# A change to a kernel

A Trainium2 kernel in raw Bass. Each change is traced through the code before it is run; then its result is given, and at the end why.

## The inputs

From the reference program:

~~~python
D_MODEL = 1024
BATCH = 1
SEQ = 256
DEPTH = 1
N_HEADS = 8
N_KV_HEADS = 2
HEAD_DIM = 64
WINDOW = 128
BLOCK = 128
ATTN_Q = N_HEADS * HEAD_DIM
ATTN_KV = N_KV_HEADS * HEAD_DIM
N_BUCKETS = 32
MAX_EXACT = N_BUCKETS // 2
MAX_DISTANCE = 128
GM_WIDTH = 512
GM_GROUPS = 4
GM_GROUP_DIM = GM_WIDTH // GM_GROUPS
GM_CHUNK = 128
IN_WIDTH = ATTN_Q + 2 * ATTN_KV + 2 * GM_WIDTH + 2 * D_MODEL
N_GROUPS = 4
EXPERTS_PER_GROUP = 8
N_EXPERTS = N_GROUPS * EXPERTS_PER_GROUP
TOP_K = 2
D_EXPERT = 512
MOE_BLOCK = 128
EPS = 1e-6
NEG = -1e30
DEPTH_2 = 2
CHUNK = 64
CONV_CH = 512
CONV_WIDTH = 3
GLA_HEADS = 4
GLA_DK = 64
GLA_DV = 128
GLA_KW = GLA_HEADS * GLA_DK
GLA_VW = GLA_HEADS * GLA_DV
GATE_RANK = 16
GATE_NORMALIZER = 16.0
GATE_LOG_MIN = -1.0
MIX_WIDTH = CONV_CH + GLA_VW
IN_WIDTH_2 = 3 * CONV_CH + 2 * GLA_KW + 2 * GLA_VW + GATE_RANK
D_FF = 2816
N_EXPERTS_2 = 8
D_FF_EXPERT = 2816
N_DENSE = (DEPTH_2 + 1) // 2
N_MOE = DEPTH_2 // 2
LN_EPS = 1e-5
RMS_EPS = 1e-6
def setup_inputs(seed=0):
    out = dict(first_inputs(seed))
    for name, value in second_inputs(seed + 1).items():
        if name != "x":
            out[name + "_2"] = value
    return out
def setup_inputs(seed=0):
    import zlib
    import numpy as np
    out = dict(_drawn_inputs(seed))
    spreads = {}
    factors = {'sinks': 4.456,
     'gm_ln_g': 3.038,
     'gm_ln_b': 2.764,
     'b_router_g': 8.0,
     'b_router_e': 3.885,
     'gk_b_2': 7.548,
     'gla_norm_w_2': 5.591}
    for name, (base, spread) in spreads.items():
        noise = np.random.default_rng([zlib.crc32(name.encode()), seed]).standard_normal(out[name].shape)
        drawn = base * np.exp(spread * noise) if base else spread * noise
        out[name] = jnp.asarray(drawn.astype(out[name].dtype))
    for name, factor in factors.items():
        out[name] = (out[name] * factor).astype(out[name].dtype)
    return out
~~~

## The kernel

This version passes the check below. Parts that the changes do not touch are left out, as marked.

~~~python
from contextlib import ExitStack
import math
import numpy as np
import concourse.bass as bass
from concourse import mybir
F32 = mybir.dt.float32
I32 = mybir.dt.int32
ALU = mybir.AluOpType
ACT = mybir.ActivationFunctionType
AX = mybir.AxisListType.X
P = 128
HALF = 64
D = 1024
KD = D // P
T = 256
TT = T // P
CH = 512
SLOTS = 6
SLOT = KD * CH
FU = 256
# ... lines 21 to 28 left out
NE1 = NG * EG
F1 = 512
NE2 = 8
# ... lines 32 to 43 stand in the diff
SH1, SC1, G1, SH2, SC2, G2 = range(6)
SQ, SK, SV, SGU, SGV, SGA, SGB = 0, 512, 640, 768, 1280, 1792, 2816
# ... lines 46 to 52 left out
class Count:
    def __init__(self, sem):
        self.sem, self.n = sem, 0
class Ring:
    def __init__(self):
        self.seq, self.loads = 0, [0] * SLOTS
    def take(self, dmas):
        i, s = self.seq, self.seq % SLOTS
        self.seq += 1
        self.loads[s] += 16 * dmas
        return s, self.loads[s], (i - SLOTS + 1 if i >= SLOTS else None)
    def loop(self, n, body):
        base, loads = self.seq, list(self.loads)
        per = 16 * (body // SLOTS)
        self.seq += n * body
        self.loads = [v + per * n for v in self.loads]
        def at(r, j):
            s = (base + j) % SLOTS
            return s, r * per + (loads[s] + 16 * (j // SLOTS + 1)), r * body + (base + j - SLOTS + 1)
        return at
def build(nc, a, out):
    with ExitStack() as ctx:
        def sb(name, shape, dt=F32):
            return ctx.enter_context(nc.sbuf_tensor(name, shape, dt))
        def sem(name):
            return ctx.enter_context(nc.semaphore(name))
        ring = sb("ring", [P, SLOTS, SLOT])
# ... lines 80 to 103 left out
        stat = sb("stat", [P, 128])
# ... lines 105 to 108 left out
        combine = sb("combine", [P, TT, NE1 + EPG1])
        slot_of = sb("slot_of", [P, TT, NE1 + EPG1])
        chosen_by = sb("chosen_by", [P, TT, NE1])
        fits = sb("fits", [P, 2], I32)
        iota = sb("iota", [P, SL])
# ... lines 114 to 172 left out
        silu_g = view(0, 2, 2 * T)
        hid = view(1024, 2, 4 * T)
        h_tok = view(3072, TT, D)
        xT = view(5120, KD, SL)
        y_slot = view(6144, D)
        pick = view(7168, TT, SL)
        pickw = view(7424, TT, SL)
        pickT = view(7680, TT, P)
        yT = view(7936, KD, CAP2)
        ada_w = view(3072, 2, KD, CH)
        ada_part = view(11264, 2, CH)
# ... lines 184 to 189 stand in the diff
              for ph in ("moe1", "ffn", "moe2")]
        ada_step, ada_cols, cleared = (sem(s) for s in ("ada_step", "ada_cols", "cleared"))
        ada_full = [sem(f"ada_full{i}") for i in range(2)]
        got_x, got_vec, got_pos, got_spatial, got_router, got_rows = (
            sem(s) for s in ("got_x", "got_vec", "got_pos", "got_spatial", "got_router", "got_rows"))
        got_layer, got_gains = sem("got_layer"), sem("got_gains")
        stored = sem("stored")
        consts_step, first_consts, bias_started, consts_ready = (
            sem(s) for s in ("consts_step", "first_consts", "bias_started", "consts_ready"))
        dist_ready, bias_pool, pool_step = sem("dist_ready"), sem("bias_pool"), sem("pool_step")
        act_step = sem("act_step")
# ... lines 201 to 204 left out
        S = {s: Count(sem(s)) for s in names}
        H = {s: c.sem for s, c in S.items()}
        silu_c, exps_done, sink_exp, gk_e, gk_l, router_exp = (
            sem(s) for s in ("silu_c", "exps_done", "sink_exp", "gk_e", "gk_l", "router_exp"))
        block = ctx.enter_context(nc.Block())
        def chunk_k(w, c0, c1):
            return w.rearrange("(k p) n -> p k n", p=P)[:, :, c0:c1]
        def slot(s, kt, cols):
            return ring[:, s, 0:kt * cols].rearrange("p (k n) -> p k n", k=kt)
# ... lines 214 to 223 stand in the diff
        A_MIX = [A_FIRST + 12 * layer for layer in range(2)]
        W_OUT_CUTS = [(0, 512), (512, 1024)]
        @block.sync
        def _(sp):
            r = Ring()
            def load(parts):
                s, _, free = r.take(len(parts))
                if free is not None:
                    sp.wait_ge(ring_free, free)
# ... lines 233 to 238 left out
            def load_chunks(w, c0, c1):
                for c in range(c0, c1):
                    load([chunk_k(w, c * CH, (c + 1) * CH)])
            def load_ada2(c0, c1):
                load_chunks(a["ada_w_2"][0], c0, c1)
            def load_at(at, i, j, src):
                s, _, free = at(i, j)
                kt, n = src.shape[1], src.shape[2]
# ... lines 247 to 255 stand in the diff
            sp.wait_ge(got_spatial, 32)
            load_chunks(a["w_ada"][0], 1, 4)
            w = a["w_in"][0]
            s, _, free = r.take(8)
            assert free is None
# ... lines 261 to 287 left out
            for layer in range(2):
# ... lines 289 to 292 left out
                if layer == 0:
# ... lines 294 to 296 left out
                    def load_chunk(c):
                        if c < 2:
                            sp.wait_ge(H["mix_ready"], 2)
                        else:
                            sp.wait_ge(ada_step, KD * (c - 1))
                        sp.dma_start(ada_w[:, c % 2, :, :], chunk_k(a["ada_w_2"][1], c * CH, (c + 1) * CH))\
                          .then_inc(ada_full[c % 2], 16)
                    for u, n in enumerate(W2):
# ... lines 305 to 308 left out
                            load_chunk(2 * u - 2)
                            load_chunk(2 * u - 1)
# ... lines 311 to 325 stand in the diff
        @block.gpsimd
        def _(pool):
# ... lines 328 to 417 left out
        def _(act):
# ... lines 419 to 438 left out
            act.activation(csT[:, 1, :], colA[:, 72:80], ACT.Silu).then_inc(silu_c, 1)
# ... lines 440 to 495 left out
            def dense_silu(q, i, per):
                for j in range(per):
                    act.wait_ge(q["gate_full"], i * per + (j + 1))
                    act.activation(silu_g[:, j % 2, :], ps[:, 4, :], ACT.Silu).then_inc(q["silu_done"], 1)
            def slot_silu(q, i, per, j, n):
                act.wait_ge(q["gate_full"], i * per + (j + 1))
                act.activation(silu_g[:, j % 2, 0:n], ps[:, 6, 0:n], ACT.Silu).then_inc(q["silu_done"], 1)
            def first_experts():
# ... lines 504 to 506 left out
                with act.If(flag == 1):
                    with act.Fori(0, NE1 // 2) as i:
                        for a_ in range(2):
                            slot_silu(q, i, 2, a_, F1 // P * CAP1)
                with act.Else():
                    with act.Fori(0, NE1 // 2) as i:
                        dense_silu(q, i, 2 * F1 // FU)
            def second_experts():
                q = PH[2]
                act.wait_ge(H["fits_ready"], 2)
# ... lines 517 to 524 stand in the diff
            def tokens():
                for t in range(TT):
                    for half in range(2):
# ... lines 528 to 538 left out
            for layer in range(2):
# ... lines 540 to 552 left out
                for t in range(TT):
                    bank = group()
                    act.activation(sg_tok[:, t, :], ps[:, bank, :], ACT.Silu).then_inc(a_free, 1)
# ... lines 556 to 571 left out
        def _(dve):
            nv, nf = [0], [0]
            def step(ins, name="dve_step", wait=True):
                c = S[name]
                c.n += 1
                ins.then_inc(c.sem, 1)
                if wait:
                    dve.wait_ge(c.sem, c.n)
# ... lines 580 to 891 left out
            def slots(layer, ne, cap, extra):
# ... lines 893 to 896 left out
                else:
                    step(dve.memset(ps[:, 4:6, 0:4 * CAP2], 0.0), wait=False)
                b = group()
                step(dve.memset(slot_of[:, :, ne:ne + extra], -1.0), wait=False)
                step(dve.memset(combine[:, :, ne:ne + extra], 0.0))
                place = slot_of[:, :, 0:ne]
# ... lines 903 to 911 left out
            def ada_sums(c):
# ... lines 913 to 915 left out
                part = ada_part[:, c % 2, :]
                for k in range(KD):
# ... lines 918 to 920 left out
                    else:
                        ins = dve.scalar_tensor_tensor(out=part, in0=src, scalar=csT[:, 1, k:k + 1],
                                                       in1=part, op0=ALU.mult, op1=ALU.add)
                    ins.then_inc(ada_step, 1)
                    dve.wait_ge(ada_step, KD * c + k + 1)
            def dense_product(q, i, per, j, unit, h):
                dve.wait_ge(q["silu_done"], i * per + (j + 1))
                dve.wait_ge(q["up_full"], i * per + (j + 1))
# ... lines 929 to 935 stand in the diff
                        ins = dve.scalar_tensor_tensor(out=dst, in0=ps[:, 2 * t + half, :], scalar=weight(t),
                                                       in1=dst, op0=ALU.mult, op1=ALU.add)
                ins.then_inc(q["y_free"], 1)
                dve.wait_ge(q["y_free"], e + 1)
            def weight_of(e):
                return lambda t: combine[:, t, bass.ds(e, 1)]
# ... lines 942 to 944 left out
            def side_free(q, banks, ins, i, k):
                ins.then_inc(q["side_free"], 1)
                dve.wait_ge(q["side_free"], i * len(banks) + (len(banks) + k + 1))
            def build_picks(q, g, epg, cap):
                for a_ in range(epg):
                    for t in range(TT):
                        place = slot_of[:, t, bass.ds(g * epg + a_, 1)]
                        weight = combine[:, t, bass.ds(g * epg + a_, 1)]
                        dve.tensor_scalar(pickw[:, t, a_ * cap:(a_ + 1) * cap], iota[:, 0:cap], place, weight,
                                          ALU.is_equal, ALU.mult)
                        ins = dve.tensor_scalar(pick[:, t, a_ * cap:(a_ + 1) * cap], iota[:, 0:cap], place, None,
                                                ALU.is_equal)
                ins.then_inc(q["pick_ready"], 1)
            def dispatched(q, banks, i, k, width):
                for c in range(2):
                    b = side(q, banks, i, k + c)
                    side_free(q, banks, dve.tensor_copy(xT[:, 4 * c:4 * c + 4, 0:width],
                                                        ps[:, b, 0:4 * width].rearrange("p (a b) -> p a b", a=4)), i, k + c)
# ... lines 963 to 972 left out
            def slot_product(q, i, per, j, n):
                dve.wait_ge(q["silu_done"], i * per + (j + 1))
                dve.wait_ge(q["up_full"], i * per + (j + 1))
                dve.tensor_tensor(hid[:, j % 2, 0:n], silu_g[:, j % 2, 0:n], ps[:, 7, 0:n], ALU.mult)\
                   .then_inc(q["hid_ready"], 1)
            def first_slots(q, cap):
                width = EPG1 * cap
                build_picks(q, 0, EPG1, cap)
                dve.memset(stat[:, 126:127], 0.0).then_inc(q["side_free"], 5)
                dispatched(q, SIDE1, -1, 5, width)
                dve.memset(stat[:, 127:128], 0.0).then_inc(q["y_free"], 1)
                with dve.Fori(0, NE1 // 2) as i:
# ... lines 985 to 990 left out
                    dve.wait_ge(ring_free, i * 6 + (MOE1_SEQ + 6))
                    for half in range(2):
                        ins = dve.tensor_copy(y_slot[0:width, half * CH:(half + 1) * CH], ps[0:width, 4 + half, :])
                    ins.then_inc(q["y_free"], 1)
                combined(q, SIDE1, NE1 // 2, 0)
            def first_all(q):
                per = 2 * F1 // FU
                with dve.Fori(0, NE1 // 2) as i:
# ... lines 999 to 1026 stand in the diff
                    ins.then_inc(q["y_free"], 1)
                    dve.wait_ge(q["y_free"], i * 2 + 2)
                    dve.memset(ps[:, 4:6, 0:4 * cap], 0.0).then_inc(q["y_free"], 1)
                slotted(NE2)
                combined(q, SIDE2, NE2, 2)
            def second_all(q):
# ... lines 1033 to 1039 stand in the diff
                    first_slots(PH[0], CAP1)
                with dve.Else():
                    first_all(PH[0])
# ... lines 1043 to 1060 left out
            for layer in range(2):
# ... lines 1062 to 1174 left out
                if layer == 0:
# ... lines 1176 to 1183 left out
                    for t in range(TT):
                        for half in range(2):
                            dve.wait_ge(PH[1]["y_full"], 2 * t + half + 1)
# ... lines 1187 to 1190 left out
                    dve.memset(stat[:, 122:123], 0.0).then_inc(PH[1]["y_free"], 1)
                else:
# ... lines 1193 to 1216 left out
                    layer_norm(D, x, LN_EPS)
                    gain_x()
                    step(dve.memset(stat[:, 121:122], 0.0), "x_ready")
        @block.tensor
        def _(pe):
# ... lines 1222 to 1244 stand in the diff
                nv[0] += 1
                return (nv[0] - 1) % 4
# ... lines 1247 to 1251 left out
            def take(dmas=1):
                s, full, _ = r.take(dmas)
                pe.wait_ge(ring_full[s], full)
                return s
# ... lines 1256 to 1300 left out
            def feature_major(w, rhs, tiles, bank, cols=lambda f: f * P, kt=KD, m=P):
                for i, f in enumerate(tiles):
                    for k in range(kt):
                        last = mm(ps[0:m, bank, i * T:(i + 1) * T], w[:, k, cols(f):cols(f) + m], rhs(k),
                                         start=(k == 0), stop=(k == kt - 1))
                return last
# ... lines 1307 to 1311 left out
            def h_rhs(k):
# ... lines 1313 to 1324 left out
            for g in range(2):
                feature_major(slot(s, KD, CH), h_rhs, (2 * g, 2 * g + 1), gv_()).then_inc(v_full, 1)
# ... lines 1327 to 1334 left out
            for g in range(2):
                feature_major(slot(s, KD, CH), h_rhs, (2 * g, 2 * g + 1), ga_()).then_inc(a_full, 1)
            free()
            s = take()
            for t in range(TT):
                token_major(h_lhs, slot(s, KD, CH), t, 0, CH, ga_()).then_inc(a_full, 1)
            free()
            for part in range(2):
                ada_chunks(0, 4)
                for c in range(2):
                    s = take()
                    for g in range(2):
                        feature_major(slot(s, KD, CH), h_rhs, (2 * g, 2 * g + 1), ga_()).then_inc(a_full, 1)
# ... lines 1348 to 1371 left out
            for g in range(4):
                feature_major(slot(s, 4, D), lambda k: guT[:, k, :], (2 * g, 2 * g + 1), gv_(), kt=4).then_inc(v_full, 1)
# ... lines 1374 to 1396 left out
            for g in range(4):
                feature_major(slot(s, 4, D), lambda k: yaT[:, k, :], (2 * g, 2 * g + 1), gv_(), kt=4).then_inc(v_full, 1)
# ... lines 1399 to 1412 left out
            def router(w, n):
                bank = gv_()
                for t in range(TT):
# ... lines 1416 to 1440 stand in the diff
                    last = mm(ps[:, 6, 4 * c + f:4 * c + f + 1], ada_part[:, c % 2, f * P:(f + 1) * P], ones[:, 0:1],
                              start=True, stop=True)
                last.then_inc(ada_cols, 1)
            def full_at(at, i, j):
                s, full, _ = at(i, j)
                pe.wait_ge(ring_full[s], full)
                return s
            def first_all(q, at):
                per = 2 * F1 // FU
# ... lines 1450 to 1470 stand in the diff
                used = same[-1] + n if same else max(j for j in range(k, n) if banks[j] == banks[k])
                pe.wait_ge(q["side_free"], i * n + (used + 1))
                return banks[k]
            def dispatch(q, banks, i, k, picks, width):
                pe.wait_ge(q["pick_ready"], picks)
                for c in range(2):
                    bank = side(q, banks, i, k + c)
                    for kt in range(4):
                        for t in range(TT):
                            last = mm(ps[:, bank, kt * width:(kt + 1) * width],
                                      h_tok[:, t, (4 * c + kt) * P:(4 * c + kt + 1) * P], pick[:, t, 0:width],
                                      start=(t == 0), stop=(t == TT - 1))
                    last.then_inc(q["side_full"], 1)
            def first_dispatch(q, banks, k, width):
                pe.wait_ge(q["pick_ready"], 1)
# ... lines 1486 to 1492 left out
            def combine_(q, banks, i, k, width):
                for c in range(4):
                    t, half = c // 2, c % 2
                    mm(ps[:, side(q, banks, i, k + c), :], pickT[0:width, t, :], y_slot[0:width, half * CH:(half + 1) * CH],
                       start=True, stop=True).then_inc(q["side_full"], 1)
            def weights_turned(q, banks, i, k, width):
                bank = side(q, banks, i, k)
                for t in range(TT):
                    last = tr(ps[0:width, bank, t * P:(t + 1) * P], pickw[:, t, 0:width], ident[:, :])
                last.then_inc(q["side_full"], 1)
# ... lines 1503 to 1510 left out
            def gate_in(q, s, n, i, per, j, cap, at):
                if j:
                    pe.wait_ge(q["silu_done"], i * per + j)
                by_halves(s, n, 6, cap, at).then_inc(q["gate_full"], 1)
                free()
            def up_in(q, s, n, i, per, j, cap, at):
                if j:
                    pe.wait_ge(q["hid_ready"], i * per + j)
                by_halves(s, n, 7, cap, at).then_inc(q["up_full"], 1)
            def first_slots(q, at, cap):
                width, kf = EPG1 * cap, F1 // P
                first_dispatch(q, SIDE1, 5, width)
                with pe.Fori(0, NE1 // 2) as i:
                    pe.wait_ge(q["side_free"], i * 7 + 7)
                    gate_in(q, full_at(at, i, 0), F1, i, 2, 0, cap, 0)
                    up_in(q, full_at(at, i, 1), F1, i, 2, 0, cap, 0)
                    pe.wait_ge(q["y_free"], i + 1)
# ... lines 1528 to 1535 left out
                    pe.wait_ge(q["hid_ready"], i * 2 + 2)
                    for half in range(2):
                        for f in range(kf):
                            for a_ in range(2):
                                last = mm(ps[a_ * cap:(a_ + 1) * cap, 4 + half, :], hid[:, a_, f * cap:(f + 1) * cap],
                                          slot(rows[a_], kf, D)[:, f, half * CH:(half + 1) * CH],
                                          start=(f == 0), stop=(f == kf - 1))
                    last.then_inc(ring_free, 2)
# ... lines 1544 to 1562 stand in the diff
                        bank = side(q, SIDE2, i, half)
                        for j in range(4):
# ... lines 1565 to 1587 stand in the diff
                pe.wait_ge(q["side_free"], 9 * (NE2 + 1) + 6)
            def settled():
                assert not owed[0]
                pe.wait_ge(v_free, nv[0])
                pe.wait_ge(a_free, na[0])
            def first_experts():
                assert r.seq == MOE1_SEQ
                at = r.loop(NE1 // 2, 6)
                settled()
                flag = pe.value_load(fits[0:1, 0:1], min_val=0, max_val=1)
                with pe.If(flag == 1):
                    first_slots(PH[0], at, CAP1)
                with pe.Else():
# ... lines 1601 to 1613 stand in the diff
                        bank = ga_()
                        for j in range(4):
                            last = tr(ps[:, bank, j * P:(j + 1) * P], hT[:, 4 * half + j, t * P:(t + 1) * P], ident[:, :])
# ... lines 1617 to 1630 left out
            for layer in range(2):
# ... lines 1632 to 1634 left out
                feature_major(glow_w, h_rhs, (0,), gv_(), cols=lambda f: 0, m=16).then_inc(v_full, 1)
                def features():
                    s = take()
                    for g in range(2):
                        feature_major(slot(s, KD, CH), h_rhs, (2 * g, 2 * g + 1), gv_()).then_inc(v_full, 1)
# ... lines 1640 to 1642 left out
                for g in range(2):
                    feature_major(w, h_rhs, (2 * g, 2 * g + 1), gv_()).then_inc(v_full, 1)
# ... lines 1645 to 1667 left out
                for t in range(TT):
                    token_major(h_lhs, slot(s, KD, CH), t, 0, CH, gv_()).then_inc(v_full, 1)
# ... lines 1670 to 1691 left out
                for par in range(2):
                    base, bank = DK * par, gv_()
                    for t in range(TT):
                        for f in range(2):
                            at = (2 * t + f) * P
                            hd = 2 * f + par
                            last = mm(ps[:, bank, at:at + DV], scT[:, par, 2 * t + f, :],
                                      v2[:, t, hd * DV:(hd + 1) * DV], start=True, stop=False,
                                      skip_group_check=True)
                            for c in (2 * t, 2 * t + 1):
# ... lines 1702 to 1704 left out
                                last = mm(ps[ob:ob + CK, bank, at:at + DV],
                                          q2T[base:base + DK, f, c * CK:(c + 1) * CK],
                                          state[base:base + DK, c - 1, f, :], start=False, stop=True,
                                          skip_group_check=True)
                    last.then_inc(v_full, 1)
                s = take()
                for t in range(TT):
                    token_major(h_lhs, slot(s, KD, CH), t, 0, CH, ga_()).then_inc(a_full, 1)
# ... lines 1713 to 1735 left out
                if layer == 0:
# ... lines 1737 to 1739 left out
                    assert r.seq == FFN_SEQ
                    last_u = len(W2) - 1
                    before = [(), (0,), (2,), (4, 5), (6, 7), (8, 9)]
                    behind = [(), (1,), (3,), (), (), (10,)]
                    for u, n in enumerate(W2):
# ... lines 1745 to 1755 stand in the diff
                        for half in range(2):
                            for u in (last_u - 1, last_u):
                                kf = W2[u] // P
                                for f in range(kf):
                                    last = mm(ps[:, 2 * t + half, :], hid[:, u % 2, f * T + t * P:f * T + (t + 1) * P],
                                              slot(rows[u % 2], kf, D)[:, f, half * CH:(half + 1) * CH],
                                              start=False, stop=(u == last_u and f == kf - 1))
                            last.then_inc(PH[1]["y_full"], 1)
                    free(2)
                    ada_columns(11)
                    pe.wait_ge(PH[1]["y_free"], 1)
# ... lines 1767 to 1791 left out
~~~

## The check

Each version is built for the chip and then run in the instruction-level simulator with its race detector on. The run must end, and the outputs must be finite and agree with the reference within bounds. A version can fail by a data race, a semaphore race, a deadlock, NaN or inf, wrong values, a read of memory that it has not written, or a refusal by the build. The simulator fills memory that was never written with NaN and refuses most reads of bytes that still belong to an earlier tile.

## Change 1, to the kernel above

~~~diff
--- before.py
+++ after.py
@@ -32,12 +32,17 @@
 F2 = 2816
 W2 = [min(CH, F2 - c) for c in range(0, F2, CH)]
 S2 = F2 // FU
+UNITS = F2 // CH
+TAIL = F2 - UNITS * CH
+PIECES = 4
+FREES = 2 * PIECES + 1
 SL = 128
-CAP1, CAP2 = 64, 96
+CAP1, CAP2 = 64, 80
 EPG1, EPG2 = SL // CAP1, SL // CAP2
 ADA_CHUNKS = 6 * D // CH
 SIDE1 = (0, 1, 2, 3, 0, 1, 2)
 SIDE2 = (0, 1, 2, 3, 0, 1, 2, 3, 0)
+UP_BANKS = (7, 3)
 GH, DK, DV, CK = 4, 64, 128, 64
 GK_DIV, GK_MIN = 16.0, -1.0
 ALPHA = 4.0 ** 0.25
@@ -184,6 +189,11 @@
         ps = ctx.enter_context(nc.psum_tensor("ps", [P, 8, CH], F32))
         ring_full = [sem(f"ring_full{i}") for i in range(SLOTS)]
         ring_free = sem("ring_free")
+        gate_piece = [sem(f"gate_piece{i}") for i in range(PIECES)]
+        up_block = sem("up_block")
+        down_piece = [sem(f"down_piece{i}") for i in range(PIECES)]
+        tail_full = {n: sem(f"tail_{n}") for n in ("gate", "up", "down")}
+        unit_free, tail_free = sem("unit_free"), sem("tail_free")
         v_full, v_free, a_full, a_free = sem("v_full"), sem("v_free"), sem("a_full"), sem("a_free")
         PH = [{n: sem(f"{n}_{ph}") for n in ("gate_full", "up_full", "silu_done", "hid_ready", "y_free", "y_full",
                                              "side_full", "side_free", "pick_ready")}
@@ -214,10 +224,13 @@
         MOE1_SEQ = ADA_CHUNKS + 8 + 4 + 10
         FFN_SEQ = MOE1_SEQ + 3 * NE1 + 2 + 8
         MOE2_SEQ = FFN_SEQ + 3 * len(W2) + 8
-        def gate_at(u):
-            return 3 * u - 1 if u else 0
-        def down_at(u):
-            return min(3 * u + 4, 3 * len(W2) - 1)
+        def moe2_slot(j):
+            return (MOE2_SEQ + j) % SLOTS
+        gate_w, up_w = slot(moe2_slot(0), KD, CH), slot(moe2_slot(1), KD, CH)
+        down_w = slot(moe2_slot(2), CH // P, D)
+        tail_gate_w = ring[:, moe2_slot(3), 0:KD * TAIL].rearrange("p (k n) -> p k n", k=KD)
+        tail_up_w = ring[:, moe2_slot(3), KD * TAIL:2 * KD * TAIL].rearrange("p (k n) -> p k n", k=KD)
+        tail_down_w = slot(moe2_slot(4), TAIL // P, D)
         C_IN2 = [(1536, 2048), (0, 512), (2048, 2560), (512, 1024), (1024, 1536), (2560, 3072)]
         A_FIRST = 2 + 12 + 2 + 4
         A_HT = [16, A_FIRST + 24]
@@ -247,9 +260,9 @@
                 sp.wait_ge(ring_free, free)
                 sp.dma_start(slot(s, kt, n), src).then_inc(ring_full[s], 16)
             def expert_cols(w, e, c0, n):
-                return w[bass.ds(e, 1), :, c0:c0 + n].rearrange("o (k p) n -> p (o k) n", p=P)
+                return w[bass.ds(e, 1), :, bass.ds(c0, n)].rearrange("o (k p) n -> p (o k) n", p=P)
             def expert_rows(w, e, c0, n):
-                return w[bass.ds(e, 1), c0:c0 + n, :].rearrange("o (k p) n -> p (o k) n", p=P)
+                return w[bass.ds(e, 1), bass.ds(c0, n), :].rearrange("o (k p) n -> p (o k) n", p=P)
             load_chunks(a["w_ada"][0], 0, 1)
             sp.wait_ge(got_vec, 112)
             sp.wait_ge(got_pos, 64)
@@ -311,15 +324,41 @@
                     load_ffn_down(len(W2) - 1)
                     load_chunk(10)
                     load_chunk(11)
-            at = r.loop(NE2, 3 * len(W2))
-            with sp.Fori(0, NE2) as e:
-                for u, n in enumerate(W2):
-                    load_at(at, e, gate_at(u), expert_cols(a["moe_w_gate_2"][0], e, u * CH, n))
-                    load_at(at, e, gate_at(u) + 1, expert_cols(a["moe_w_up_2"][0], e, u * CH, n))
-                    if u:
-                        load_at(at, e, down_at(u - 1), expert_rows(a["moe_w_down_2"][0], e, (u - 1) * CH, W2[u - 1]))
-                u = len(W2) - 1
-                load_at(at, e, down_at(u), expert_rows(a["moe_w_down_2"][0], e, u * CH, W2[u]))
+            assert r.seq == MOE2_SEQ
+            wg, wu, wd = a["moe_w_gate_2"][0], a["moe_w_up_2"][0], a["moe_w_down_2"][0]
+            KP = KD // PIECES
+            def load_unit(e, c0, waits):
+                gate, up, down = expert_cols(wg, e, c0, CH), expert_cols(wu, e, c0, CH), expert_rows(wd, e, c0, CH)
+                for p in range(PIECES):
+                    sp.wait_ge(*waits(p))
+                    sp.dma_start(gate_w[:, KP * p:KP * (p + 1), :], gate[:, KP * p:KP * (p + 1), :])\
+                      .then_inc(gate_piece[p], 16)
+                sp.wait_ge(*waits(PIECES))
+                for p in range(PIECES):
+                    sp.dma_start(up_w[:, KP * p:KP * (p + 1), :], up[:, KP * p:KP * (p + 1), :])\
+                      .then_inc(up_block, 16)
+                for f in range(PIECES):
+                    sp.wait_ge(*waits(PIECES + 1 + f))
+                    sp.dma_start(down_w[:, f:f + 1, :], down[:, f:f + 1, :]).then_inc(down_piece[f], 16)
+            def load_tail(e, waits):
+                c0 = UNITS * CH
+                sp.wait_ge(*waits[0])
+                sp.dma_start(tail_gate_w, expert_cols(wg, e, c0, TAIL)).then_inc(tail_full["gate"], 16)
+                sp.wait_ge(*waits[1])
+                sp.dma_start(tail_up_w, expert_cols(wu, e, c0, TAIL)).then_inc(tail_full["up"], 16)
+                sp.wait_ge(*waits[2])
+                sp.dma_start(tail_down_w, expert_rows(wd, e, c0, TAIL)).then_inc(tail_full["down"], 16)
+            first = MOE2_SEQ - SLOTS + 1
+            load_unit(0, 0, lambda j: (ring_free, first + max(0, j - PIECES + 1 if j <= PIECES else 2)))
+            load_tail(0, [(ring_free, first + 3), (ring_free, first + 3), (ring_free, first + 4)])
+            def more_units(e):
+                with sp.Fori(0, UNITS - 1) as u:
+                    load_unit(e, u * CH + CH, lambda j: (unit_free, e * (FREES * UNITS) + u * FREES + (j + 1)))
+            with sp.Fori(0, NE2 - 1) as e:
+                more_units(e)
+                load_tail(e + 1, [(tail_free, e * 2 + 1), (tail_free, e * 2 + 2), (PH[2]["y_full"], e + 1)])
+                load_unit(e + 1, 0, lambda j: (unit_free, e * (FREES * UNITS) + (FREES * (UNITS - 1) + j + 1)))
+            more_units(NE2 - 1)
             sp.wait_ge(H["x_ready"], 1)
             sp.dma_start(out[0].rearrange("(t p) d -> p t d", p=P), x[:, :, :]).then_inc(stored, 16)
             sp.wait_ge(stored, 16)
@@ -517,8 +556,13 @@
                 flag = act.value_load(fits[0:1, 1:2], min_val=0, max_val=1)
                 with act.If(flag == 1):
                     with act.Fori(0, NE2) as i:
-                        for u, n in enumerate(W2):
-                            slot_silu(q, i, len(W2), u, n // P * CAP2)
+                        with act.Fori(0, UNITS) as u:
+                            act.wait_ge(q["gate_full"], i * (UNITS + 1) + u + 1)
+                            act.activation(silu_g[:, 0, 0:CH // P * CAP2], ps[:, 6, 0:CH // P * CAP2], ACT.Silu)\
+                               .then_inc(q["silu_done"], 1)
+                        act.wait_ge(q["gate_full"], i * (UNITS + 1) + (UNITS + 1))
+                        act.activation(silu_g[:, 0, 0:TAIL // P * CAP2], ps[:, 6, 0:TAIL // P * CAP2], ACT.Silu)\
+                           .then_inc(q["silu_done"], 1)
                 with act.Else():
                     with act.Fori(0, NE2) as i:
                         dense_silu(q, i, S2)
@@ -929,7 +973,7 @@
                 dve.tensor_tensor(hid[:, unit % 2, h * 2 * T:(h + 1) * 2 * T], silu_g[:, j % 2, :], ps[:, 5, :], ALU.mult)\
                    .then_inc(q["hid_ready"], 1)
             def dense_sum(q, downs, e, weight):
-                dve.wait_ge(ring_free, downs)
+                dve.wait_ge(*downs)
                 for t in range(TT):
                     for half in range(2):
                         dst = tok[:, t, half * CH:(half + 1) * CH]
@@ -999,28 +1043,48 @@
                     for j in range(per):
                         dense_product(q, i, per, j, j // 2, j % 2)
                     for a_ in range(2):
-                        dense_sum(q, i * 6 + (MOE1_SEQ + 5 + a_), i * 2 + a_, weight_of(i * 2 + a_))
+                        dense_sum(q, (ring_free, i * 6 + (MOE1_SEQ + 5 + a_)), i * 2 + a_, weight_of(i * 2 + a_))
             def second_slots(q, cap):
-                units = len(W2)
-                build_picks(q, 0, 1, cap)
-                dve.memset(stat[:, 126:127], 0.0).then_inc(q["side_free"], 7)
-                dispatched(q, SIDE2, -1, 7, cap)
-                dve.memset(stat[:, 127:128], 0.0).then_inc(q["y_free"], 1)
+                halves = 2 * UNITS + 1
+                def place_of(g):
+                    return [slot_of[:, t, bass.ds(g, 1)] for t in range(TT)]
+                def build_pick(g):
+                    for t, place in enumerate(place_of(g)):
+                        ins = dve.tensor_scalar(pick[:, t, 0:cap], iota[:, 0:cap], place, None, ALU.is_equal)
+                    ins.then_inc(q["pick_ready"], 1)
+                def build_pickw(g):
+                    for t, place in enumerate(place_of(g)):
+                        ins = dve.tensor_scalar(pickw[:, t, 0:cap], iota[:, 0:cap], place, combine[:, t, bass.ds(g, 1)],
+                                                ALU.is_equal, ALU.mult)
+                    ins.then_inc(q["pick_ready"], 1)
+                def product(unit, part, c0, n, bank):
+                    dve.wait_ge(q["silu_done"], unit)
+                    dve.wait_ge(q["up_full"], part)
+                    dve.tensor_tensor(hid[:, 0, c0:c0 + n], silu_g[:, 0, c0:c0 + n], ps[:, bank, c0:c0 + n], ALU.mult)\
+                       .then_inc(q["hid_ready"], 1)
                 def slotted(i):
                     for half in range(2):
                         b = side(q, SIDE2, i, half)
                         side_free(q, SIDE2, dve.tensor_copy(y_slot[0:cap, half * CH:(half + 1) * CH], ps[0:cap, b, :]),
                                   i, half)
+                build_pick(0)
+                build_pickw(0)
+                dve.memset(stat[:, 126:127], 0.0).then_inc(q["side_free"], 7)
+                dispatched(q, SIDE2, -1, 7, cap)
+                dve.memset(stat[:, 127:128], 0.0).then_inc(q["y_free"], 1)
                 with dve.Fori(0, NE2) as i:
+                    build_pick(i + 1)
+                    with dve.Fori(0, UNITS) as u:
+                        for h in range(2):
+                            product(i * (UNITS + 1) + u + 1, i * halves + u * 2 + (h + 1), h * 2 * cap, 2 * cap,
+                                    UP_BANKS[h])
                     slotted(i)
-                    slot_product(q, i, units, 0, W2[0] // P * cap)
+                    product(i * (UNITS + 1) + (UNITS + 1), i * halves + halves, 0, TAIL // P * cap, UP_BANKS[0])
                     combined(q, SIDE2, i, 2)
                     picked(q, SIDE2, i, 6, cap)
-                    build_picks(q, i + 1, 1, cap)
-                    for u in range(1, units):
-                        slot_product(q, i, units, u, W2[u] // P * cap)
+                    build_pickw(i + 1)
                     dispatched(q, SIDE2, i, 7, cap)
-                    dve.wait_ge(ring_free, i * (3 * units) + (MOE2_SEQ + 3 * units))
+                    dve.wait_ge(q["y_full"], i + 1)
                     for half in range(2):
                         ins = dve.tensor_copy(yT[:, 4 * half:4 * half + 4, :],
                                               ps[:, 4 + half, 0:4 * cap].rearrange("p (a b) -> p a b", a=4))
@@ -1033,7 +1097,7 @@
                 with dve.Fori(0, NE2) as i:
                     for j in range(S2):
                         dense_product(q, i, S2, j, j // 2, j % 2)
-                    dense_sum(q, i * (3 * len(W2)) + (MOE2_SEQ + 3 * len(W2)), i, weight_of(i))
+                    dense_sum(q, (q["y_full"], i + 1), i, weight_of(i))
             def first_experts():
                 flag = dve.value_load(fits[0:1, 0:1], min_val=0, max_val=1)
                 with dve.If(flag == 1):
@@ -1222,23 +1286,24 @@
             r = Ring()
             nv, na = [0], [0]
             owed = [0]
+            owed_to = [ring_free]
             def mm(*args, **kw):
                 ins = pe.matmul(*args, **kw)
                 if owed[0]:
-                    ins.then_inc(ring_free, owed[0])
+                    ins.then_inc(owed_to[0], owed[0])
                     owed[0] = 0
                     return None
                 return ins
             def tr(*args):
                 ins = pe.transpose(*args)
                 if owed[0]:
-                    ins.then_inc(ring_free, owed[0])
+                    ins.then_inc(owed_to[0], owed[0])
                     owed[0] = 0
                     return None
                 return ins
-            def free(n=1):
+            def free(n=1, to=ring_free):
                 assert not owed[0]
-                owed[0] = n
+                owed[0], owed_to[0] = n, to
             def gv_():
                 if nv[0] >= 4:
                     pe.wait_ge(v_free, nv[0] - 3)
@@ -1416,25 +1481,24 @@
                     last = token_major(h_lhs, w, t, 0, n, bank, at=t * n)
                 last.then_inc(v_full, 1)
             router(w_router, 36)
-            def dense_in(q, gate_s, up_s, n, i, per, j):
+            def dense_in(q, gate, up, n, i, per, j):
                 for h in range(n // FU):
                     if j + h:
                         pe.wait_ge(q["silu_done"], i * per + (j + h))
-                    feature_major(slot(gate_s, KD, n), h_rhs, (2 * h, 2 * h + 1), 4).then_inc(q["gate_full"], 1)
+                    feature_major(gate, h_rhs, (2 * h, 2 * h + 1), 4).then_inc(q["gate_full"], 1)
                     if j + h:
                         pe.wait_ge(q["hid_ready"], i * per + (j + h))
-                    feature_major(slot(up_s, KD, n), h_rhs, (2 * h, 2 * h + 1), 5).then_inc(q["up_full"], 1)
-                free(2)
-            def dense_down(q, s, n, i, per, j, unit, opens, closes):
+                    feature_major(up, h_rhs, (2 * h, 2 * h + 1), 5).then_inc(q["up_full"], 1)
+            def dense_down(q, w, n, i, per, j, unit, opens, closes):
                 for h in range(n // FU):
                     pe.wait_ge(q["hid_ready"], i * per + (j + h + 1))
                     for t in range(TT):
                         for half in range(2):
                             for f in (2 * h, 2 * h + 1):
                                 last = mm(ps[:, 2 * t + half, :], hid[:, unit % 2, f * T + t * P:f * T + (t + 1) * P],
-                                          slot(s, n // P, D)[:, f, half * CH:(half + 1) * CH],
+                                          w[:, f, half * CH:(half + 1) * CH],
                                           start=(opens and f == 0), stop=(closes and f == n // P - 1))
-                last.then_inc(ring_free, 1)
+                return last
             def ada_columns(c):
                 pe.wait_ge(ada_step, KD * (c + 1))
                 for f in range(4):
@@ -1450,21 +1514,32 @@
                 with pe.Fori(0, NE1 // 2) as i:
                     for a_ in range(2):
                         gate_s = full_at(at, i, 2 * a_)
-                        dense_in(q, gate_s, full_at(at, i, 2 * a_ + 1), F1, i, per, 2 * a_)
-                    dense_down(q, full_at(at, i, 4), F1, i, per, 0, 0, True, True)
-                    s = full_at(at, i, 5)
+                        up_s = full_at(at, i, 2 * a_ + 1)
+                        dense_in(q, slot(gate_s, KD, F1), slot(up_s, KD, F1), F1, i, per, 2 * a_)
+                        free(2)
+                    w = slot(full_at(at, i, 4), F1 // P, D)
+                    dense_down(q, w, F1, i, per, 0, 0, True, True).then_inc(ring_free, 1)
+                    w = slot(full_at(at, i, 5), F1 // P, D)
                     pe.wait_ge(q["y_free"], i * 2 + 1)
-                    dense_down(q, s, F1, i, per, 2, 1, True, True)
+                    dense_down(q, w, F1, i, per, 2, 1, True, True).then_inc(ring_free, 1)
                 pe.wait_ge(q["y_free"], NE1)
-            def second_all(q, at):
-                last_u = len(W2) - 1
+            def unit_ready(sems, n, dmas=1):
+                for s in sems:
+                    pe.wait_ge(s, n * (16 * dmas) + 16 * dmas)
+            def second_all(q):
                 with pe.Fori(0, NE2) as i:
-                    for u, n in enumerate(W2):
-                        gate_s = full_at(at, i, gate_at(u))
-                        dense_in(q, gate_s, full_at(at, i, gate_at(u) + 1), n, i, S2, 2 * u)
-                        if u:
-                            dense_down(q, full_at(at, i, down_at(u - 1)), W2[u - 1], i, S2, 2 * u - 2, u - 1, u == 1, False)
-                    dense_down(q, full_at(at, i, down_at(last_u)), W2[last_u], i, S2, 2 * last_u, last_u, False, True)
+                    for u in range(UNITS):
+                        unit_ready(gate_piece, i * UNITS + u)
+                        unit_ready([up_block], i * UNITS + u, PIECES)
+                        dense_in(q, gate_w, up_w, CH, i, S2, 2 * u)
+                        free(PIECES + 1, unit_free)
+                        unit_ready(down_piece, i * UNITS + u)
+                        dense_down(q, down_w, CH, i, S2, 2 * u, u, u == 0, False).then_inc(unit_free, PIECES)
+                    unit_ready([tail_full["gate"], tail_full["up"]], i)
+                    dense_in(q, tail_gate_w, tail_up_w, TAIL, i, S2, 2 * UNITS)
+                    free(2, tail_free)
+                    unit_ready([tail_full["down"]], i)
+                    dense_down(q, tail_down_w, TAIL, i, S2, 2 * UNITS, UNITS, False, True).then_inc(q["y_full"], 1)
                 pe.wait_ge(q["y_free"], NE2)
             def side(q, banks, i, k):
                 n, same = len(banks), [j for j in range(k) if banks[j] == banks[k]]
@@ -1544,19 +1619,49 @@
                 pe.wait_ge(q["y_free"], NE1 // 2 + 1)
                 combine_(q, SIDE1, NE1 // 2, 0, width)
                 pe.wait_ge(q["side_free"], 7 * (NE1 // 2 + 1) + 4)
-            def second_slots(q, at, cap):
-                units = len(W2)
-                def down(i, u):
-                    s, kf = full_at(at, i, down_at(u)), W2[u] // P
-                    pe.wait_ge(q["hid_ready"], i * units + (u + 1))
+            def second_slots(q, cap):
+                halves = 2 * UNITS + 1
+                def by_rows(n, k):
+                    for f in range(CH // P):
+                        for c in range(2):
+                            last = mm(ps[c * HALF:(c + 1) * HALF, 6, f * cap:(f + 1) * cap],
+                                      gate_w[:, k, f * P + c * HALF:f * P + (c + 1) * HALF], xT[:, k, 0:cap],
+                                      start=(k == 0 and f == 0), stop=(k == KD - 1),
+                                      skip_group_check=True)
+                    return last
+                def by_tiles(w, bank, tiles):
+                    for f in tiles:
+                        for k in range(KD):
+                            for c in range(2):
+                                last = mm(ps[c * HALF:(c + 1) * HALF, bank, f * cap:(f + 1) * cap],
+                                          w[:, k, f * P + c * HALF:f * P + (c + 1) * HALF], xT[:, k, 0:cap],
+                                          start=(k == 0), stop=(k == KD - 1))
+                    return last
+                def down(w, f, stop):
                     for dt in range(KD):
-                        for f in range(kf):
-                            for c in range(2):
-                                last = mm(ps[c * HALF:(c + 1) * HALF, 4 + dt // 4, (dt % 4) * cap:(dt % 4 + 1) * cap],
-                                          slot(s, kf, D)[:, f, dt * P + c * HALF:dt * P + (c + 1) * HALF],
-                                          hid[:, u % 2, f * cap:(f + 1) * cap], start=False,
-                                          stop=(u == units - 1 and f == kf - 1), skip_group_check=True)
-                    last.then_inc(ring_free, 1)
+                        for c in range(2):
+                            last = mm(ps[c * HALF:(c + 1) * HALF, 4 + dt // 4, (dt % 4) * cap:(dt % 4 + 1) * cap],
+                                      w[:, f, dt * P + c * HALF:dt * P + (c + 1) * HALF],
+                                      hid[:, 0, f * cap:(f + 1) * cap], start=False, stop=stop, skip_group_check=True)
+                    return last
+                def unit(i, u):
+                    n = i * UNITS + u
+                    for p in range(PIECES):
+                        unit_ready([gate_piece[p]], n)
+                        for k in range(KD // PIECES * p, KD // PIECES * (p + 1)):
+                            last = by_rows(n, k)
+                        last.then_inc(unit_free if p < PIECES - 1 else q["gate_full"], 1)
+                    free(1, unit_free)
+                    unit_ready([up_block], n, PIECES)
+                    for h in range(2):
+                        by_tiles(up_w, UP_BANKS[h], (2 * h, 2 * h + 1)).then_inc(q["up_full"], 1)
+                    free(1, unit_free)
+                    pe.wait_ge(q["y_free"], i * 2 + 1)
+                    for f in range(PIECES):
+                        unit_ready([down_piece[f]], n)
+                        if f % 2 == 0:
+                            pe.wait_ge(q["hid_ready"], i * halves + u * 2 + (f // 2 + 1))
+                        down(down_w, f, False).then_inc(unit_free, 1)
                 def turned(i):
                     pe.wait_ge(q["y_free"], i * 2 + 1)
                     for half in range(2):
@@ -1565,23 +1670,27 @@
                             last = tr(ps[0:cap, bank, j * P:(j + 1) * P], yT[:, 4 * half + j, :], ident[:, :])
                         last.then_inc(q["side_full"], 1)
                 first_dispatch(q, SIDE2, 7, cap)
-                for i in range(NE2):
+                with pe.Fori(0, NE2) as i:
                     pe.wait_ge(q["side_free"], i * 9 + 9)
-                    for u, n in enumerate(W2):
-                        gate_in(q, full_at(at, i, gate_at(u)), n, i, units, u, cap, 0)
-                        if u == 0:
-                            turned(i)
-                        up_in(q, full_at(at, i, gate_at(u) + 1), n, i, units, u, cap, 0)
-                        if u == 0:
-                            pe.wait_ge(q["side_free"], i * 9 + 11)
-                            combine_(q, SIDE2, i, 2, cap)
-                            free()
-                            weights_turned(q, SIDE2, i, 6, cap)
-                        else:
-                            free()
-                            down(i, u - 1)
-                    dispatch(q, SIDE2, i, 7, i + 2, cap)
-                    down(i, units - 1)
+                    with pe.Fori(0, UNITS) as u:
+                        unit(i, u)
+                    unit_ready([tail_full["gate"]], i)
+                    by_tiles(tail_gate_w, 6, range(TAIL // P)).then_inc(q["gate_full"], 1)
+                    free(1, tail_free)
+                    turned(i)
+                    unit_ready([tail_full["up"]], i)
+                    by_tiles(tail_up_w, UP_BANKS[0], range(TAIL // P)).then_inc(q["up_full"], 1)
+                    pe.wait_ge(q["side_free"], i * 9 + 11)
+                    combine_(q, SIDE2, i, 2, cap)
+                    free(1, tail_free)
+                    pe.wait_ge(q["pick_ready"], i * 2 + 2)
+                    weights_turned(q, SIDE2, i, 6, cap)
+                    dispatch(q, SIDE2, i, 7, i * 2 + 3, cap)
+                    unit_ready([tail_full["down"]], i)
+                    pe.wait_ge(q["hid_ready"], i * halves + halves)
+                    for f in range(TAIL // P):
+                        last = down(tail_down_w, f, f == TAIL // P - 1)
+                    last.then_inc(q["y_full"], 1)
                 turned(NE2)
                 pe.wait_ge(q["side_free"], 9 * NE2 + 11)
                 combine_(q, SIDE2, NE2, 2, cap)
@@ -1601,13 +1710,12 @@
                     first_all(PH[0], at)
             def second_experts():
                 assert r.seq == MOE2_SEQ
-                at = r.loop(NE2, 3 * len(W2))
                 settled()
                 flag = pe.value_load(fits[0:1, 1:2], min_val=0, max_val=1)
                 with pe.If(flag == 1):
-                    second_slots(PH[2], at, CAP2)
+                    second_slots(PH[2], CAP2)
                 with pe.Else():
-                    second_all(PH[2], at)
+                    second_all(PH[2])
             def find_slots(layer, ne):
                 for t in range(TT):
                     for half in range(2):
@@ -1745,11 +1853,13 @@
                         for c in before[u]:
                             ada_columns(c)
                         gate_s = take()
-                        dense_in(PH[1], gate_s, take(), n, 0, S2, 2 * u)
+                        dense_in(PH[1], slot(gate_s, KD, n), slot(take(), KD, n), n, 0, S2, 2 * u)
+                        free(2)
                         for c in behind[u]:
                             ada_columns(c)
                         if 0 < u < last_u:
-                            dense_down(PH[1], take(), W2[u - 1], 0, S2, 2 * u - 2, u - 1, u == 1, False)
+                            w = slot(take(), W2[u - 1] // P, D)
+                            dense_down(PH[1], w, W2[u - 1], 0, S2, 2 * u - 2, u - 1, u == 1, False).then_inc(ring_free, 1)
                     rows = [take(), take()]
                     pe.wait_ge(PH[1]["hid_ready"], S2)
                     for t in range(TT):
~~~

### Trace

1. Hunks in order.
 - Constants: UNITS = 2816//512 = 5, TAIL = 256, FREES = 9, CAP2 96→80 (EPG2 stays 1), UP_BANKS (7, 3).
 - Semaphores: `gate_piece`, `up_block`, `down_piece`, `tail_full`, `unit_free`, `tail_free`.
 - Fixed ring views: gate, up and down in slots 0 to 2 past MOE2_SEQ, tail gate and up sharing slot 3, tail down in slot 4.
 - SP: `expert_cols/rows` take `bass.ds`; piecewise loads replace `load_at`.
 - ACT: inner loop over units, bank 6 into `silu_g[:,0]`.
 - DVE: `dense_sum` takes a pair; `second_slots` splits pick and pickw, with products by half.
 - - PE: `free(n, to)`, dense helpers take views and `dense_down` returns `last`, `second_slots` and `second_all` rewritten, call sites adapted.

2. Ring views. A slot holds 8*512 = 4096 floats. Tail gate fills 0:2048 and tail up 2048:4096 of slot 3; tail down is 2*1024 = 2048. They do not overlap.

3. First loads. Ring load i waits for `i - SLOTS + 1` frees, so slot j past MOE2_SEQ needs `first + j`. The lambda gives 0 for j = 0..3, 1 for j = 4 and 2 for j = 5..8; the tail takes 3, 3, 4. Each equals the slot's own threshold.

4. Does `unit_free` count 9 per unit? In `unit`: three gate pieces, one owed after the fourth (placed on the first up matmul), one owed after up (on the first down matmul), four downs: 9. The dense branch gives 5 + 4 = 9. SP, loading unit u+1 of expert e, waits `e*45 + u*9 + j+1`: j = 0..3 for gate pieces, 4 for up, 5..8 for down. For (e+1, unit 0) the base is e*45 + 36, the last unit. The Trainium skill states that matmuls start and complete in program order, so count m names one known release. Values agree for first, middle and last trips.

5. Full counts. Each gate and down piece has its own semaphore, 16 per unit, and PE waits `n*16 + 16`. `up_block` receives four DMAs, 64 per unit, and PE waits `n*64 + 64`. Can the next unit's DMA fill the count early? It is issued only after PE released that buffer, which follows PE's own wait. The Trainium skill's warning about DMAs sharing a semaphore concerns partial counts; here the wait is for the full sum.

6. Tail loads. SP's load for e+1 waits `tail_free` 2e+1 and 2e+2, then `y_full` e+1. PE raises the gate release on the first `turned` transpose, the up release on the first `weights_turned` transpose, and `y_full` on the last down matmul. SP then stands before unit 0 of e+1, but PE's tail of e needs nothing from that load. No cycle.

7. Owed releases and `None`. `combine_` chains `.then_inc` on each matmul, so an owed count there would fail. The gate's count is consumed in `turned`, and the up count is set only after `combine_`. In `weights_turned` the second transpose supplies `last`. At each Fori body's end nothing is owed.

8. Gate accumulation in bank 6. `start=(k == 0 and f == 0)` for each c clears the whole bank on that c's two quadrants. Do f = 1..3 at k = 0 add stale data? Their bits are clear after the f = 0 start, so they overwrite, then accumulate for k = 1..7. The Trainium skill gives exactly this idiom, start only on the first matmul in the bank with disjoint columns. `by_tiles` finishes all k of one f before the next start.

9. The old waits, on `silu_done` before the gate and on `hid_ready` before up, are gone. Does PE overwrite bank 6 while ACT reads it? Before gate u+1, PE ran all downs of u, waiting `hid_ready` at 11i + 2u + 1 and 11i + 2u + 2. DVE raises these after its wait on `silu_done` 6i + u + 1, so ACT is finished, and DVE's reads of banks 7 and 3 too. Across experts, the tail's wait `11i + 11` covers bank 6 and bank 7.

10. `hid[:,0]` is now a single buffer. DVE's product for u+1 waits `up_full` from matmuls issued after the downs of u, and PE completes in order. Inside a unit, half 0 is columns 0:160 and half 1 is 160:320; down f = 0, 1 reads the former only. Bank 3 columns 160:320 are exactly what tiles 2 and 3 wrote. `silu_g[:,0]` is rewritten only after the next `gate_full`, itself behind `hid_ready`.

11. Bank 3 is also a side bank (k = 3 and k = 7). Up half 1 writes it after `side_free` 9i + 9, which for i = 0 is 7 + 2 and includes the dispatched copies. Combine k = 3 comes after the last unit's `hid_ready`. Closed both ways.

12. Picks. `pick_ready`: pick(0) 1, pickw(0) 2, pick(i+1) 2i+3, pickw(i+1) 2i+4. PE waits 1, 2i+2 and 2i+3. The rewrite of pick at the top of i follows `dispatched(i-1)`, which waited for PE's dispatch; the rewrite of pickw follows `picked(i)`, which waited for the turn. The body of `first_dispatch` is partly left out, so only its wait of 1 is certain. Index 8 on the last trip is the extra column holding -1 and 0.

13. Order of DVE against PE: units, `turned` and `slotted`, tail up and tail product, combine, turn, dispatch, tail down, `y_full`. DVE's tail product needs tail up, which PE issues before waiting `side_free` 9i + 11; `slotted` has only its own sides to wait for. No circle. `y_free` is 2i+1 at the downs of i, after the memset of banks 4 and 5 over 4*80 columns, so `start=False` adds to zero or overwrites.

14. First trip of `turned(0)`: it reads yT, whose first fill stands in left-out lines; the old order also read it before the first expert's copy, and only the view's width shrank. `combined(0)` likewise.

15. Dense branch. In(u) then down(u): 11 products per expert, and down(0) waits `hid_ready` i*11 + 1, which DVE gives after `dense_sum(i-1)`. The single `y_full` comes from the returned last matmul. First-expert and FFN call sites still give `ring_free` 2 and 1 per use.

16. CAP2 = 80: all partition ranges start at 0 or 64; bank use is 320 of 512 columns; `xT` width is 128. If a load exceeds 80, the `fits` flag selects the dense branch; its computation is left out, but it takes the cap as a parameter.

17. Weighing. No count disagrees. The riskiest new accesses are bank 3 under removed waits, closed by `pe.wait_ge(q["hid_ready"], i * halves + u * 2 + (f // 2 + 1))`, and single-buffered `hid`, whose rewrite is closed by DVE's wait on `up_full`. What remains is the builder's acceptance of nested expressions and hidden initial fills. The forecast is a pass.

Verdict before the run: it passes the check (chance of passing: 82 in 100).

### Result

The version passed the check.

## Why change 1 passed

A near version failed with a data race:

~~~text
PsumBankConflict: PSUM bank conflict (core 0): DVE READ(ps) and the earlier PE WRITE(ps) both use PSUM bank 7, partitions 0-31, and nothing orders them: the earlier instruction is PE instruction #8040 and engine DVE is only synchronized with PE instructions through #8029.
Prior Instruction I-7954 :  PE Matmult out=[dt.float32@ps_set+3744:[[4096, 64], [1, 80]]] in=[dt.float32@arena_set+5760:[[13824, 128], [1, 80]], dt.float32@ring_set+23296:[[24576, 128], [1, 64]]] start_tensor_calc=False stop_tensor_calc=False tile_size=(128, 64) tile_position=(0, 0) 
[cut]
~~~

From that version to this one (the hunks that bear on the fault; 2 others are left out):

~~~diff
--- before.py
+++ after.py
@@ -43,4 +43,5 @@
 SIDE1 = (0, 1, 2, 3, 0, 1, 2)
 SIDE2 = (0, 1, 2, 3, 0, 1, 2, 3, 0)
+UP_BANKS = (7, 3)
 GH, DK, DV, CK = 4, 64, 128, 64
 GK_DIV, GK_MIN = 16.0, -1.0
@@ -1057,8 +1058,8 @@
                                                 ALU.is_equal, ALU.mult)
                     ins.then_inc(q["pick_ready"], 1)
-                def product(unit, part, c0, n):
+                def product(unit, part, c0, n, bank):
                     dve.wait_ge(q["silu_done"], unit)
                     dve.wait_ge(q["up_full"], part)
-                    dve.tensor_tensor(hid[:, 0, c0:c0 + n], silu_g[:, 0, c0:c0 + n], ps[:, 7, c0:c0 + n], ALU.mult)\
+                    dve.tensor_tensor(hid[:, 0, c0:c0 + n], silu_g[:, 0, c0:c0 + n], ps[:, bank, c0:c0 + n], ALU.mult)\
                        .then_inc(q["hid_ready"], 1)
                 def slotted(i):
@@ -1076,7 +1077,8 @@
                     with dve.Fori(0, UNITS) as u:
                         for h in range(2):
-                            product(i * (UNITS + 1) + u + 1, i * halves + u * 2 + (h + 1), h * 2 * cap, 2 * cap)
+                            product(i * (UNITS + 1) + u + 1, i * halves + u * 2 + (h + 1), h * 2 * cap, 2 * cap,
+                                    UP_BANKS[h])
                     slotted(i)
-                    product(i * (UNITS + 1) + (UNITS + 1), i * halves + halves, 0, TAIL // P * cap)
+                    product(i * (UNITS + 1) + (UNITS + 1), i * halves + halves, 0, TAIL // P * cap, UP_BANKS[0])
                     combined(q, SIDE2, i, 2)
                     picked(q, SIDE2, i, 6, cap)
@@ -1652,5 +1655,5 @@
                     unit_ready([up_block], n, PIECES)
                     for h in range(2):
-                        by_tiles(up_w, 7, (2 * h, 2 * h + 1)).then_inc(q["up_full"], 1)
+                        by_tiles(up_w, UP_BANKS[h], (2 * h, 2 * h + 1)).then_inc(q["up_full"], 1)
                     free(1, unit_free)
                     pe.wait_ge(q["y_free"], i * 2 + 1)
~~~

The easiest place to break is the pair of half products inside a unit. PE issues both halves of the up projection back to back, with one `.then_inc(q["up_full"], 1)` per half, and DVE multiplies half 0 as soon as `dve.wait_ge(q["up_full"], part)` passes, while PE may still be writing half 1.

In the near version both halves used bank 7: `by_tiles(up_w, 7, (2 * h, 2 * h + 1))`, read through `ps[:, 7, c0:c0 + n]`. The columns are disjoint (0:160 and 160:320), but the bank and partitions are shared. Its message reports this: a DVE read and a PE write both on bank 7, partitions 0-31, DVE synchronized only through PE #8029 against PE #8040. The printed write starts at offset 3744 = 7*512 + 160, the first column of half 1, so the DVE read is most likely half 0's product.

Here `UP_BANKS[h]` puts half 1 in bank 3, so that overlap is between two banks. Bank 3's side uses are kept apart by `pe.wait_ge(q["side_free"], i * 9 + 9)` before the units and by the `hid_ready` waits before the combine.

The deciding rule, that two engines may not use one PSUM bank and quadrant at once even at different columns, is stated by the Trainium skill's PSUM page and enforced by the message. Two other hunks of this difference are not printed.

On a chip. No chip run of this version is shown, and a pass in the simulator leaves that open.

The trace in hindsight. Steps 9 to 11 decided it: they follow banks 6, 7 and 3 through the waits that replaced the old ones. Step 10 notes that half 1 has its own bank 3 but argues from columns; that the split of banks is what permits DVE's read beside PE's write goes unsaid. Step 16's "320 of 512 columns" covers only the cap-wide tiles: `turned` and `combine_` write all 512 columns of a side bank, which still fits. Steps 12 and 14 rested on left-out parts of `first_dispatch`, `combined` and the first fill of yT, and step 16 on the left-out computation of `fits`. The pass settles the builder's acceptance of the nested loop expressions, and, for the branch the test inputs took, those fills. Which branch of `fits` ran is not printed for this version; the near version's message names an 80-column matmul of the second experts' slot branch, so that branch ran there, and the dense branch is not shown.

To carry over. When a product is split so that VectorE consumes one half of a TensorE output while TensorE writes the other, check that the halves lie in different PSUM banks or quadrants, since disjoint columns of one bank still collide.
